# A change to a kernel

A Trainium2 kernel in Tile. Each change is traced through the code before it is run; then its result is given, and at the end why.

## The inputs

From the reference program:

~~~python
D_MODEL = 1024
BATCH = 1
SEQ = 512
DEPTH = 1
CHUNK = 64
EPS = 1e-6
D_A = D_MODEL
CONV_A = 3
D_B = D_MODEL
LRU_HEADS = 16
LRU_BW = D_B // LRU_HEADS
CONV_B = 4
LRU_C = 8.0
D_C = D_MODEL
RWKV_HEAD = 64
RWKV_HEADS = D_C // RWKV_HEAD
R_W = 64
R_A = 64
R_V = 32
R_G = 128
LNX_EPS = RWKV_HEAD * 1e-5
D_FF = 4 * D_MODEL
N_BRANCH = 3
COLS_A = 3 * D_A
COLS_B = 2 * D_B
COLS_GATE = N_BRANCH * D_MODEL
COLS_C = 3 * D_C + R_W + R_A + R_G
N_IN = COLS_A + COLS_B + COLS_GATE + COLS_C
kernel_name = "hybrid_conv_rglru_rwkv7_block"
_drawn_inputs = setup_inputs
def setup_inputs(seed: int = 0) -> dict:
    key = jax.random.key(seed)
    ks = iter(jax.random.split(key, 48))
    L = DEPTH
    def nrm(shape, scale):
        return jax.random.normal(next(ks), shape, jnp.float32) * scale
    def uni(shape, lo, hi):
        return jax.random.uniform(next(ks), shape, jnp.float32, lo, hi)
    rad = uni((L, D_B), 0.9, 0.999)
    lru_a_param = jnp.log(jnp.expm1(-jnp.log(rad)))
    LV = max(L - 1, 0)
    return {
        "x": nrm((BATCH, SEQ, D_MODEL), 1.0),
        "norm1_g": 1.0 + nrm((L, D_MODEL), 0.05),
        "w_in": nrm((L, D_MODEL, N_IN), D_MODEL ** -0.5),
        "merge_b": nrm((L, COLS_GATE), 0.01),
        "conv_a_w": nrm((L, CONV_A, D_A), CONV_A ** -0.5),
        "lru_conv_w": nrm((L, CONV_B, D_B), CONV_B ** -0.5),
        "lru_conv_b": nrm((L, D_B), 0.01),
        "lru_wa": nrm((L, LRU_HEADS, LRU_BW, LRU_BW), LRU_BW ** -0.5),
        "lru_ba": nrm((L, D_B), 0.01),
        "lru_wi": nrm((L, LRU_HEADS, LRU_BW, LRU_BW), LRU_BW ** -0.5),
        "lru_bi": nrm((L, D_B), 0.01),
        "lru_a_param": lru_a_param,
        "rwkv_mu": uni((L, COLS_C), 0.0, 1.0),
        "rwkv_w0": uni((L, D_C), -6.0, 1.0),
        "rwkv_w2": nrm((L, R_W, D_C), 0.1 * R_W ** -0.5),
        "rwkv_a0": nrm((L, D_C), 0.1),
        "rwkv_a2": nrm((L, R_A, D_C), 0.1 * R_A ** -0.5),
        "rwkv_g2": nrm((L, R_G, D_C), R_G ** -0.5),
        "rwkv_kk": 0.85 + nrm((L, D_C), 0.05),
        "rwkv_ka": 1.0 + nrm((L, D_C), 0.05),
        "rwkv_rk": nrm((L, RWKV_HEADS, RWKV_HEAD), 0.1),
        "rwkv_lnx_g": 1.0 + nrm((L, D_C), 0.05),
        "rwkv_lnx_b": nrm((L, D_C), 0.01),
        "rwkv_v0": 1.0 + nrm((LV, D_C), 0.1),
        "rwkv_v1": nrm((LV, D_MODEL, R_V), D_MODEL ** -0.5),
        "rwkv_v2": nrm((LV, R_V, D_C), 0.1 * R_V ** -0.5),
        "w_out": nrm((L, D_MODEL, D_MODEL), D_MODEL ** -0.5),
        "norm2_g": 1.0 + nrm((L, D_MODEL), 0.05),
        "mlp_w1": nrm((L, D_MODEL, D_FF), D_MODEL ** -0.5),
        "mlp_w2": nrm((L, D_FF, D_MODEL), D_FF ** -0.5),
        "final_g": 1.0 + nrm((D_MODEL,), 0.05),
    }
def setup_inputs(seed=0):
    import zlib
    import numpy as np
    out = dict(_drawn_inputs(seed))
    spreads = {}
    factors = {'merge_b': 8.0,
     'lru_conv_b': 8.0,
     'lru_ba': 173.692,
     'lru_bi': 64.0,
     'rwkv_w2': 8.0,
     'rwkv_a0': 5.036,
     'rwkv_a2': 5.255,
     'rwkv_kk': 4.772,
     'rwkv_ka': 4.207,
     'rwkv_lnx_g': 4.028,
     'rwkv_lnx_b': 29.548}
    for name, (base, spread) in spreads.items():
        noise = np.random.default_rng([zlib.crc32(name.encode()), seed]).standard_normal(out[name].shape)
        drawn = base * np.exp(spread * noise) if base else spread * noise
        out[name] = __import__('jax').numpy.asarray(drawn.astype(out[name].dtype))
    for name, factor in factors.items():
        out[name] = (out[name] * factor).astype(out[name].dtype)
    return out
~~~

## The kernel

This version passes the check below. Parts that the changes do not touch are left out, as marked.

~~~python
from contextlib import ExitStack
import numpy as np
import concourse.bass as bass
import concourse.tile as tile
from concourse import mybir
from concourse._compat import with_exitstack
F32 = mybir.dt.float32
F32R = mybir.dt.float32r
I32 = mybir.dt.int32
AF = mybir.ActivationFunctionType
ALU = mybir.AluOpType
AX = mybir.AxisListType.X
PSUM = bass.MemoryType.PSUM
DRAM = bass.MemoryType.DRAM
P = 128
OFF, OFFS, OFFP = 160, 20, 30
CP, CPV, CPI, CPC, CPN = 150, 20, 0, 20, 5
HOT = 6000
N_LA, N_TT, NINV, NG_T, N_LOAD = 8, 1, 24, 4, 6
N_KRV = 22
FILL = {1: (4, 13, 5), 2: (36, 13, 5), 3: (4, 13, 5)}
R0, R1, R2, R3 = 0.85, 0.8, 0.85, 1.6
NWARM = 2
NL, AHEAD = 3, 4
NPAIR, NPS = 16, 8
S = 512
AL, ALM = 256, 2048
D = 1024
KT = 8
NG = 4
NC = 8
L = 64
FF = 4096
NF = FF // P
EPS = 1e-6
LNX_EPS = 64e-5
CW = 0.6065306597126334
GELU_C = 1.5957691216057308
RSQ = 1597463007.0
PAR_N = ["mu_k", "mu_r", "kk", "ka", "rk", "w0", "a0"]
PAR_Q = ["ba", "bi", "mga", "mgb", "mgc", "mu_v", "ca0", "ca1", "ca2", "lc0", "lc1", "lc2", "lc3",
         "lcb", "ap", "lg", "lb"]
PAR = PAR_N + PAR_Q + ["n1", "n2"]
PI = {n: i for i, n in enumerate(PAR)}
HEADS = tuple((x, h) for x in range(8) for h in (1, 0))
def perm_q(q):
    g, h = q // 2, q % 2
    return np.concatenate([np.arange(64) + 64 * (4 * g + 2 * jj + h) for jj in range(2)])
PERM = np.concatenate([perm_q(q) for q in range(8)])
C_B, C_C, C_X, C_XB, C_GB, C_GA = 0, 1024, 2048, 3072, 4096, 5120
C_R, C_K, C_V, C_LR = 8192, 9216, 10240, 11264
def chunk_plan():
    cols, names = [], {}
    def add(name, c):
        names[name] = len(cols)
        cols.append(c)
# ... lines 57 to 71 left out
COLS, CN = chunk_plan()
@with_exitstack
def block_kernel(ctx, tc, xt, win, par, mulr, sw, wout, w1, w2, fg, cst, eyes, out):
    nc = tc.nc
    v, ac, gp, pe, sy = nc.vector, nc.scalar, nc.gpsimd, nc.tensor, nc.sync
    def tt(o, a, b, op):
        return v.tensor_tensor(out=o, in0=a, in1=b, op=op)
    def stt(o, a, s, b, op0, op1):
        return v.scalar_tensor_tensor(out=o, in0=a, scalar=s, in1=b, op0=op0, op1=op1)
    def ts2(o, a, s1, s2, op0, op1):
        return v.tensor_scalar(out=o, in0=a, scalar1=s1, scalar2=s2, op0=op0, op1=op1)
    MUL, ADD, SUB, MAX = ALU.mult, ALU.add, ALU.subtract, ALU.max
    def f(t):
        return t.bitcast(F32)
    cp = ctx.enter_context(tc.tile_pool(name="cp", bufs=1))
    wp = ctx.enter_context(tc.tile_pool(name="wp", bufs=2))
    dp = ctx.enter_context(tc.tile_pool(name="dp", bufs=1, space=DRAM))
    ident = cp.tile([P, P], F32, name="ident")
    bd = cp.tile([P, P], F32R, name="bd")
    mask = cp.tile([P, P], F32, name="mask")
    part = cp.tile([P, len(PAR), KT], F32, name="part")
    mul = cp.tile([P, 2], F32, name="mul")
    epst = cp.tile([P, 1], F32, name="epst")
    x2d = dp.tile([4, P, D], F32, name="x2d")
    pv = lambda n, j: part[:, PI[n], j:j + 1]
    def load_w(src):
        with tc.high_priority(offset=OFF):
            w = new_w()
            sy.dma_start(w[0], src)
            split_w(w, slice(0, D))
            return w
    def new_w():
        return (wp.tile([P, D], F32, tag="raw", name="raw", bufs=2),
                wp.tile([P, D], F32R, tag="whi", name="whi", bufs=3, align_bytes=AL),
                wp.tile([P, D], F32R, tag="wlo", name="wlo", bufs=3, align_bytes=AL))
    def split_w(w, sl):
        raw, hi, lo = w
        ac.copy(hi[:, sl], raw[:, sl])
        tt(lo[:, sl], raw[:, sl], f(hi[:, sl]), SUB)
    def load_half(w, src, i):
        sl = slice(i * S, (i + 1) * S)
        sy.dma_start(w[0][:, sl], src[:, sl])
        split_w(w, sl)
    def wslice(w, kt):
        sl = slice(kt * P, (kt + 1) * P)
        return w[1][:, sl], w[2][:, sl]
    def split(pool, src, tag, rows=slice(0, P), bufs=None):
        th, tl = tag if type(tag) is tuple else (tag + "h", tag + "l")
        hi = pool.tile([P, S], F32R, tag=th, name=th, bufs=bufs)
        lo = pool.tile([P, S], F32R, tag=tl, name=tl, bufs=bufs)
        ac.copy(hi[rows], src)
        tt(lo[rows], src, f(hi[rows]), SUB)
        return hi, lo
    def mm3(ps, wh, wl, xh, xl, start=True, stop=True):
        pe.matmul(ps, wh, xh, start=start, stop=False)
        pe.matmul(ps, wh, xl, start=False, stop=False)
        pe.matmul(ps, wl, xh, start=False, stop=stop)
    def pin(n, mm):
        if not n:
            mm()
            return
        with tc.high_priority(offset=HOT):
            m = mm()
        if m is not None:
            tc.keep_in_program_order(m)
    def rsqrt(x, y, t):
        ts2(y.bitcast(I32), x.bitcast(I32), -0.5, RSQ, MUL, ADD)
        for _ in range(3):
            tt(t, x, y, MUL)
            stt(t, t, -0.5, y, MUL, MUL)
            stt(y, t, 1.5, y, ADD, MUL)
    def rsqrt_rows(pool, o, ps, low, scale=1.0):
        w = pool.tile([P, S], F32, tag="rqw", name="rqw")
        q = pool.tile([P, 3, 16], F32, tag="rqq", name="rqq")
        v.transpose(w, ps)
        wv = w.rearrange("p (b j) -> p b j", j=32)[:, :, 0]
        if scale == 1.0:
            v.tensor_scalar(out=q[:, 0], in0=wv, scalar1=low, scalar2=None, op0=MAX)
        else:
            ts2(q[:, 0], wv, scale, low, MUL, ADD)
        rsqrt(q[:, 0], q[:, 1], q[:, 2])
        v.transpose(o, q[:, 1].unsqueeze(2).to_broadcast([P, 16, 32]))
    ht_ctx = ExitStack()
    htp = ht_ctx.enter_context(tc.tile_pool(name="htp", bufs=1, side="right"))
    hh = htp.tile([P, KT, S], F32R, name="hh", align_bytes=AL)
    hl = htp.tile([P, KT, S], F32R, name="hl", align_bytes=AL)
    ps = ExitStack()
    pp = ps.enter_context(tc.tile_pool(name="pp", bufs=3, space=PSUM))
    pm = ps.enter_context(tc.tile_pool(name="pm", bufs=2, space=PSUM))
    pc = ps.enter_context(tc.tile_pool(name="pc", bufs=1, space=PSUM))
    pro_ctx = ExitStack()
    pro = pro_ctx.enter_context(tc.tile_pool(name="pro", bufs=1, side="right"))
    gr_ctx = ExitStack()
    sp = gr_ctx.enter_context(tc.tile_pool(name="sp", bufs=1))
    HT = S // 2
    def bv_tile(q, dt=F32):
        return sp.tile([P, S], dt, tag=f"bv{q}", name="bv" if dt == F32 else "ml", align_bytes=AL)
    BV = [None] * KT
    lgh, lgl = (sp.tile([P, S], F32R, name=n) for n in ("lgh", "lgl"))
    dv = sp.tile([P, 7, KT], F32, name="dv")
    PL = sp.tile([P, NG, 2, NC], F32, name="PL")
    p1_ctx = ExitStack()
    p1 = p1_ctx.enter_context(tc.tile_pool(name="p1", bufs=1))
    xT = p1.tile([P, KT, S], F32, tag="AXt", name="xT")
    xgh_ = [p1.tile([P, 4, S], F32R, tag=t, name="xgh") for t in ("BKT", "Z")]
    xgh = lambda kt: xgh_[kt // 4][:, kt % 4]
    xgl = pro.tile([P, KT, S], F32R, name="xgl", align_bytes=AL)
    rsb = pro.tile([P, S], F32, name="rsb")
    ones = pro.tile([P, P], F32, name="ones")
    zer = p1.tile([P, S], F32, tag="dg", name="zer")
    gp.memset(zer, 0.0)
    gp.memset(ones, 1.0)
    n1t = pro.tile([P, KT], F32, name="n1t")
# ... lines 185 to 187 left out
    for a, n in ((0, 1), (1, 1), (2, 2)):
        sy.dma_start(xT[:, a:a + n], xt[a:a + n].rearrange("k p t -> p k t"))
    load_half(wlr[0], win[CN[("lr", 0)]], 1)
    for a, n in ((4, 2), (6, 2)):
        sy.dma_start(xT[:, a:a + n], xt[a:a + n].rearrange("k p t -> p k t"))
    wlr.append(new_w())
    for i in range(2):
        load_half(wlr[1], win[CN[("lr", 1)]], i)
    gp.memset(epst[:, 0:1], EPS)
    one = cp.tile([P, 1], F32, name="one")
    gp.memset(one, 1.0)
    wu = pc.tile([P, S], F32, tag="pu", name="wu")
    for i in range(NWARM):
        pe.matmul(wu, ones, zer, start=True, stop=True)
    pst = pm.tile([P, S], F32, tag="pm", name="pst")
    warm = pro.tile([P, 1], F32, name="warm")
    ac.activation(warm, epst[:, 0:1], AF.Tanh)
    t_lr0 = pp.tile([P, S], F32, tag="pp", name="pp")
    sqp_ctx = ExitStack()
    sqp = sqp_ctx.enter_context(tc.tile_pool(name="sqp", bufs=1))
    for kt in range(KT):
        sq = (p1 if kt % 2 else sqp).tile([P, S], F32, tag=f"v{kt // 2 % 2}" if kt % 2 else f"sq{kt // 2}", name="sq")
        ac.activation(xgh(kt), xT[:, kt], AF.Copy, scale=n1t[:, kt:kt + 1])
        stt(xgl[:, kt], xT[:, kt], n1t[:, kt:kt + 1], f(xgh(kt)), MUL, SUB)
        with tc.high_priority(offset=OFFP):
            ac.activation(sq, xT[:, kt], AF.Square)
            if kt % 2 == 1:
                tt(sq, sq, sq_, ADD)
# ... lines 216 to 218 left out
    with tc.high_priority(offset=OFFP):
        rsqrt_rows(pro, rsb, pst, EPS, 1.0 / D)
    c0 = pro.tile([P, P], F32, name="c0")
    sy.dma_start(part, par)
    sy.dma_start(mul, mulr)
    sy.dma_start(c0, cst[:, P:2 * P])
    sy.dma_start(ident, cst[:, 0:P])
    sy.dma_start(mask, cst[:, 2 * P:3 * P])
    def pro_scale():
        for kt in range(KT):
            tt(xT[:, kt], xT[:, kt], rsb, MUL)
            ac.activation(hh[:, kt], xT[:, kt], AF.Copy, scale=n1t[:, kt:kt + 1])
            stt(hl[:, kt], xT[:, kt], n1t[:, kt:kt + 1], f(hh[:, kt]), MUL, SUB)
        ac.copy(bd, c0)
    def proj_raw(w, t):
        for kt in range(KT):
            mm3(t, *wslice(w, kt), xgh(kt), xgl[:, kt], start=kt == 0, stop=kt == KT - 1)
    mpd = dp.tile([KT, P, S], F32, name="mpd")
    axd = dp.tile([NC, P, NG, 2, 4, L], F32, name="axd")
    bkd = dp.tile([NC, P, NG, 2, P], F32, name="bkd")
    rtd = dp.tile([NC, P, NG, 2, L], F32, name="rtd")
    ttd = dp.tile([L, NG, NC * 4, L], F32, name="ttd")
    vtd = dp.tile([NC, L, NG, 4, L], F32, name="vtd")
    lad = [dp.tile([P, 32, 32], F32, name=f"lad{p_}") for p_ in range(2)]
    odd = [dp.tile([L, 32, 32], F32, name=f"odd{p_}") for p_ in range(2)]
    smk = p1.tile([P, S], F32, name="smk")
    gp.memset(smk, 1.0)
    gp.memset(smk.rearrange("p (c t) -> p c t", c=NC)[:, :, 0:1], 0.0)
    def proj(name):
        w = load_w(win[CN[name]])
        t = pp.tile([P, S], F32, tag="pp", name="pp")
        for kt in range(KT):
            wh, wl = wslice(w, kt)
            mm3(t, wh, wl, hh[:, kt], hl[:, kt], start=kt == 0, stop=kt == KT - 1)
            if kt % 2 == 1 and kt < KT - 1:
                yield
        return t
    def drain(gen):
        for _ in gen:
            pass
    def shift(pt, mu, omu, o):
        ac.activation(o, pt, AF.Copy, scale=omu)
        stt(o[:, 1:], pt[:, 0:S - 1], mu, o[:, 1:], MUL, ADD)
    sqp_ctx.close()
    pk_ctx = ExitStack()
    pk = pk_ctx.enter_context(tc.tile_pool(name="pk", bufs=1))
    def W(tag, bufs=1):
        return wk.tile([P, S], F32, tag=tag, name=tag, bufs=bufs)
    def WP(tag, bufs=1):
        return pk.tile([P, S], F32, tag=tag, name=tag, bufs=bufs)
    def unscaled(t, tag):
        o = pro.tile([P, S], F32, tag=tag, name=tag)
        tt(o, t, rsb, MUL)
        return o
    t_lr1 = pp.tile([P, S], F32, tag="pp", name="pp")
    proj_raw(wlr[1], t_lr1)
    omul = p1.tile([P, 2], F32, name="omul")
# ... lines 276 to 286 left out
    t_k0 = pp.tile([P, S], F32, tag="pp", name="pp")
    proj_raw(load_w(win[CN[("k", 0)]]), t_k0)
    t_r0 = pc.tile([P, S], F32, tag="pS", name="r0")
    proj_raw(load_w(win[CN[("r", 0)]]), t_r0)
    ac.activation(lr[0:64], lr[0:64], AF.Tanh)
    lws = p1.tile([P, S], F32R, name="lws")
    las = p1.tile([P, S], F32R, name="las")
# ... lines 294 to 297 left out
    with tc.high_priority(offset=OFFS):
        pro_scale()
    lg = WP("rs")
    shift(unscaled(t_lr1, "us1"), mul[:, 1:2], omul[:, 1:2], lg)
    ac.activation(lg, lg, AF.Tanh, scale=0.5)
    ts2(lg, lg, 0.5, 0.5, MUL, ADD)
    ac.copy(lgh, lg)
# ... lines 305 to 311 left out
    t0, t1, t2 = (p1.tile([P, KT], F32, name=f"spt{i}") for i in range(3))
# ... lines 313 to 315 left out
    v.tensor_scalar(out=t1, in0=t0, scalar1=2.0, scalar2=None, op0=ADD)
    v.reciprocal(t1, t1)
    tt(t0, t0, t1, MUL)
    tt(t1, t0, t0, MUL)
    v.tensor_scalar(out=t2, in0=t1, scalar1=1.0 / 19.0, scalar2=None, op0=MUL)
    for n in range(17, 1, -2):
        stt(t2, t2, 1.0 / n, t1, ADD, MUL)
    stt(t2, t2, 1.0, t0, ADD, MUL)
    v.tensor_scalar(out=t1, in0=apv, scalar1=0.0, scalar2=None, op0=MAX)
    stt(t2, t2, 2.0, t1, MUL, ADD)
    v.tensor_scalar(out=dv[:, N4], in0=t2, scalar1=-4.0, scalar2=None, op0=MUL)
    v.tensor_scalar(out=dv[:, P4], in0=t2, scalar1=4.0, scalar2=None, op0=MUL)
    def load_sw(pool, tag, j, a, n):
        raw = wp.tile([P, 2, P], F32, tag="swr", name="swr", bufs=2)
        sy.dma_start(raw[:, 0:n], sw[j, :, a:a + n])
        hi = pool.tile([P, n, P], F32R, tag=tag + "h", name=tag + "h", bufs=1)
        lo = pool.tile([P, n, P], F32R, tag=tag + "l", name=tag + "l", bufs=1)
        ac.copy(hi, raw[:, 0:n])
        m = tt(lo, raw[:, 0:n], f(hi), SUB)
        if tag == "swc":
            tc.keep_in_program_order(m)
        return hi, lo
    def c3(t):
        return t.rearrange("p (c t) -> p c t", c=NC)
    class G:
        pass
    def krv(g, G_):
        G_.AR = pk.tile([P, 2, NC, 2, L], F32, tag="AR", name="AR")
        G_.BK = pk.tile([P, 2, NC, 2, L], F32, tag="BK", name="BK")
        vs = [p1.tile([P, S], F32, tag=f"v{h}", name=f"v{h}") for h in range(2)]
        for jj in range(2):
# ... lines 347 to 353 left out
            sq = WP("a1")
            ac.activation(sq, ks, AF.Square, scale=pv("kk", j))
            sqh, sql = split(pk, sq, "b")
            yield
# ... lines 358 to 361 left out
            pw = pm.tile([P, S], F32, tag="pm", name="pw")
            pe.matmul(pw, swh[:, 0], lws, start=True, stop=False)
            pe.matmul(pw, swl[:, 0], lws, start=False, stop=True)
            sig = WP("a1")
            ac.activation(sig, pw, AF.Tanh, bias=pv("w0", j), scale=0.5)
            ac.activation(sig, sig, AF.Identity, bias=one[:, 0:1])
            pa = pm.tile([P, S], F32, tag="pm", name="pa")
            pe.matmul(pa, swh[:, 1], las, start=True, stop=False)
            pe.matmul(pa, swl[:, 1], las, start=False, stop=True)
            av = WP("a4")
            ac.activation(av, pa, AF.Tanh, bias=pv("a0", j), scale=0.5)
            yield
            pn = pm.tile([P, S], F32, tag="pm", name="pn")
# ... lines 375 to 377 left out
            rsqrt_rows(pk, kk, pn, 1e-24)
            stt(kk, ks, pv("kk", j), kk, MUL, MUL)
            cum = WP("a2")
            v.tensor_tensor_scan(out=cum, data0=smk, data1=sig, initial=0.0, op0=MUL, op1=ADD)
            PP = pk.tile([P, NC, L + 1], F32, tag="PPt", name="PPt")
            gp.memset(PP[:, :, 0:1], 1.0)
            Pt = PP[:, :, 1:L + 1]
            ac.activation(Pt, c3(cum), AF.Exp, scale=-0.5 * CW)
            v.tensor_copy(PL[:, g, jj], PP[:, :, L])
            pinv = WP("a3")
            ac.activation(pinv, cum, AF.Exp, scale=0.5 * CW)
            stt(G_.AR[:, jj, :, 0], c3(kk), -1.0, PP[:, :, 0:L], MUL, MUL)
            tt(G_.AR[:, jj, :, 1], c3(rs), Pt, MUL)
            t_ = WP("a1")
            stt(t_, av, 1.0, kk, ADD, MUL)
            stt(G_.BK[:, jj, :, 0], c3(t_), 0.5, c3(pinv), MUL, MUL)
            kp = WP("a2")
            ac.activation(kp, av, AF.Identity, scale=pv("ka", j), bias=dvp(OKA, j))
            tt(kp, kp, ks, MUL)
            tt(G_.BK[:, jj, :, 1], c3(kp), c3(pinv), MUL)
            if jj == 0:
                rk = [WP(f"rk{h}") for h in range(2)]
            for h in range(2):
                r = slice(64 * h, 64 * h + 64)
                stt(rk[h][64 * jj:64 * jj + 64], rs[r], part[r, PI["rk"], j:j + 1], kp[r], MUL, MUL)
        for jj in range(2):
            for h in range(2):
# ... lines 405 to 413 left out
        for h in range(2):
            pb = pm.tile([P, S], F32, tag="pm", name="pb")
# ... lines 416 to 420 left out
        for b in range(2):
            pt = pm.tile([P, 2, 2, P], F32, tag="pm", name="pV")
# ... lines 423 to 425 left out
            vt = p1.tile([P, 2, 2, P], F32, tag="vt", name="vt", bufs=2)
# ... lines 427 to 432 left out
    def four_banks(name):
        return [pc.tile([P, 4, P], F32, tag=t, name=name) for t in ("pu", "pS", "py")] + \
            [pm.tile([P, 4, P], F32, tag="pm", name=name)]
    def amat(g, G_):
        G_.AX = p1.tile([P, 2, NC, 4, L], F32, tag="AXt", name="AXt")
# ... lines 438 to 461 left out
        BKT = p1.tile([P, NC, 2, P], F32, tag="BKT", name="BKT")
# ... lines 463 to 469 left out
    def inverse(pr):
        Z = p1.tile([P, 2, 32, 32], F32, tag="Z", name="Z")
        la, xt = Z[:, 0], Z[:, 1]
        dg = p1.tile([P, 32, 32], F32, tag="dg", name="dg")
# ... lines 474 to 476 left out
        for _ in range(N_LA):
# ... lines 478 to 487 left out
        for _ in range(N_TT):
# ... lines 489 to 492 left out
        for _ in range(N_TT):
# ... lines 494 to 500 left out
        for _ in range(NINV):
            yield CPI
        for half in range(2):
            pg = pm.tile([P, 16, 32], F32, tag="pm", name="pG")
# ... lines 505 to 510 left out
        for _ in range(NG_T):
            yield 0
        for half in range(2):
            pg = pm.tile([P, 16, 32], F32, tag="pm", name="pT")
# ... lines 515 to 522 left out
    C = {"St": None, "c": 0}
    def load_chunk(c):
        ax = C["ph2"].tile([P, NG, 2, 4, L], F32, tag="ax", name="ax", bufs=2)
        sv = C["ph2"].tile([P, NG, 4, L], F32, tag="sv", name="sv", bufs=2)
        tc_ = C["ph2"].tile([L, NG, 4, L], F32, tag="tc", name="tc", bufs=2)
        rt = C["ph2"].tile([P, 8, L], F32, tag="rt", name="rt", bufs=2)
        bk = C["ph2"].tile([P, 8, P], F32, tag="bk", name="bk", bufs=2)
# ... lines 530 to 540 left out
    def by_tile(t):
        return t.rearrange("p (g j) v -> p g j v", j=2)
    def chain():
        nxt = load_chunk(0)
        for _ in range(N_LOAD):
            yield CPC
        for c in range(NC):
# ... lines 548 to 551 left out
            pu = pc.tile([P, 8, L], F32, tag="pu", name="pu")
            rows = slice(64, 128) if St is None else slice(0, 128)
            if St is not None:
                v.tensor_copy(sv[0:64, :, 0:2], by_tile(St[0:64]))
                ac.copy(sv[0:64, :, 2:4], by_tile(St[64:128]))
# ... lines 557 to 560 left out
            u0 = C["ph2"].tile([L, NG, 4, L], F32, tag="u0", name="u0")
            v.tensor_copy(u0[:, :, 0:2], by_tile(pu[0:64]))
            ac.copy(u0[:, :, 2:4], by_tile(pu[64:128]))
            py = pc.tile([P, 8, L], F32, tag="py", name="py")
            def out_mm(x, h, w, y, first, last, behind):
                pin(behind, lambda: pe.matmul(py[64 * h:64 * h + 64, x], w, y, start=first and x == 0, stop=last,
                                              skip_group_check=True))
            if St is not None:
                for x, h in HEADS:
                    r = slice(64 * h, 64 * h + 64)
# ... lines 571 to 579 left out
            if c < NC - 1:
                pS = pc.tile([P, 8, L], F32, tag="pS", name="pS")
# ... lines 582 to 585 left out
                Sn = C["ph2"].tile([P, 8, L], F32, tag="St", name="St", bufs=2)
                pl = PL.rearrange("p g j c -> p (g j) c")[:, :, c:c + 1].to_broadcast([P, 8, L])
                if St is None:
                    tt(Sn, pS, pl, MUL)
                else:
                    tm = C["ph2"].tile([P, 8, L], F32, tag="Stm", name="Stm")
                    tt(tm, pS, St, ADD)
                    tt(Sn, tm, pl, MUL)
            for n, (x, h) in enumerate(HEADS):
                g, e = x // 2, 2 * h + x % 2
                out_mm(x, h, ax[:, g, 1, e], sv[:, g, e], St is None, True, n or c < NC - 1)
            ac.copy(C["Y"][:, c], py)
            C["St"] = Sn
# ... lines 599 to 603 left out
    def norm(c_lo, c_hi):
        n = 8 * (c_hi - c_lo)
        Y = C["Y"][:, c_lo:c_hi].rearrange("p c x v -> p (c x) v")
        st = C["ph2"].tile([P, 3, 16], F32, tag="gst", name="gst")
# ... lines 608 to 610 left out
        sq = C["ph2"].tile([P, 16, L], F32, tag="ysq", name="ysq")[:, 0:n]
        ac.activation(sq, Y, AF.Square)
        v.tensor_reduce(out=st[:, 1, 0:n], in_=sq, op=ADD, axis=AX)
        ts2(st[:, 1, 0:n], st[:, 1, 0:n], 1.0 / 64, LNX_EPS, MUL, ADD)
        rsqrt(st[:, 1, 0:n], st[:, 2, 0:n], st[:, 0, 0:n])
        tt(Y, Y, st[:, 2, 0:n].unsqueeze(2).to_broadcast([P, n, L]), MUL)
    def fin_m(g):
        ys = [C["ph2"].tile([P, S], F32, tag="ym", name="ym", bufs=2) for _ in range(2)]
        for th in range(2):
            pt = pm.tile([P, 4, P], F32, tag="pm", name="pYt")
# ... lines 621 to 633 left out
    def gate(q):
        yc = wk.tile([P, S], F32, tag="g3", name="yc")
        gp.dma_start(yc, mpd[q])
        gt = wk.tile([P, S], F32, tag="gc", name="gc")
        t = yield from proj(("gc", q))
        ac.activation(gt, t, AF.Tanh, bias=pv("mgc", q), scale=0.5)
        swh, swl = load_sw(wk, "swc", q, 4, 1)
        pg = pm.tile([P, S], F32, tag="pm", name="pg2")
        mm3(pg, swh[:, 0], swl[:, 0], lgh, lgl)
        stt(gt, gt, 1.0, pg, ADD, MUL)
        GQ[q] = gq_tile(q)
        ac.activation(GQ[q], gt, AF.Copy, scale=dvp(HLG, q))
        stt(gt, BV[q], pv("lb", q), gt, ADD, MUL)
        stt(BV[q], gt, 0.5, yc, MUL, ADD)
        yield
    def ab(q):
# ... lines 650 to 652 left out
        u = W("u1")
        ac.activation(u, px, AF.Identity, scale=pv("lc3", q), bias=pv("lcb", q))
        for n in range(3):
            stt(u[:, 1 + n:], px[:, 0:S - 1 - n], pv(f"lc{2 - n}", q), u[:, 1 + n:], MUL, ADD)
        uh, ul = split(wk, u, "u")
        yield
# ... lines 659 to 663 left out
        t = yield from proj(("gatb", q))
        ac.activation(gt, t, AF.Tanh, bias=pv("mgb", q), scale=0.5)
        stt(gt, gt, 1.0, gb, ADD, MUL)
        yield
        cs = W("g1")
# ... lines 669 to 672 left out
        pga = pm.tile([P, S], F32, tag="pm", name="pga")
        mm3(pga, swh[:, 0], swl[:, 0], uh, ul)
        ga = W("u2")
        ac.activation(ga, pga, AF.Tanh, bias=pv("ba", q), scale=0.5)
        pgi = pm.tile([P, S], F32, tag="pm", name="pgi")
        mm3(pgi, swh[:, 1], swl[:, 1], uh, ul)
        gi = W("u3")
        ac.activation(gi, pgi, AF.Tanh, bias=pv("bi", q), scale=0.5)
        stt(u, gi, 1.0, u, ADD, MUL)
        a = W("u4")
        ac.activation(a, ga, AF.Exp, scale=dvp(N4, q), bias=dvp(N4, q))
        ac.activation(ga, ga, AF.Tanh, scale=dvp(P4, q), bias=dvp(P4, q))
        g2 = W("u3")
        ac.activation(g2, gb, AF.Square)
        ac.activation(g2, g2, AF.Copy, scale=0.044715, bias=1.0)
        tt(g2, g2, gb, MUL)
        ac.activation(g2, g2, AF.Tanh, scale=0.5 * GELU_C)
        stt(gb, g2, 1.0, gt, ADD, MUL)
        a2 = W("u5")
        ac.activation(a2, a, AF.Square)
        stt(ga, a2, 1.0, ga, ADD, MUL)
        ac.activation(ga, ga, AF.Sqrt)
        v.memset(ga[:, 0:1], 1.0)
        tt(u, u, ga, MUL)
        h = W("u5")
        v.tensor_tensor_scan(out=h, data0=a, data1=u, initial=0.0, op0=MUL, op1=ADD)
        stt(gb, gb, 0.125, h, MUL, MUL)
        yield
        xs = W("g3")
# ... lines 702 to 704 left out
        y = W("g3")
        ac.activation(y, cs, AF.Copy, scale=pv("ca2", q))
        stt(y[:, 1:], cs[:, 0:S - 1], pv("ca1", q), y[:, 1:], MUL, ADD)
        stt(y[:, 2:], cs[:, 0:S - 2], pv("ca0", q), y[:, 2:], MUL, ADD)
        yield
        bs = W("u3")
# ... lines 711 to 715 left out
        t = yield from proj(("ga", q))
        ac.activation(gt, t, AF.Tanh, bias=pv("mga", q), scale=0.5)
        stt(y, gt, 1.0, y, ADD, MUL)
        stt(gb, y, 0.5, gb, MUL, ADD)
        gp.dma_start(mpd[q], gb)
        yield
    def chainit(*gens):
        for x_ in gens:
            yield from x_
    def weave(crit, fill, r, base=CP):
        acc, cp = 0.0, base
        while True:
            with tc.high_priority(offset=cp):
                c = next(crit, weave)
            if c is weave:
                break
            cp = base if c is None else c
            acc += r
            while acc >= 1.0:
                acc -= 1.0
                next(fill, None)
    M = {}
    wk_ctx = ExitStack()
    wk = wk_ctx.enter_context(tc.tile_pool(name="wk", bufs=1, side="right"))
    GS = [G() for _ in range(NG)]
# ... lines 741 to 743 left out
        for _ in range(lead):
# ... lines 745 to 747 left out
        for _ in krv(g, GS[g]):
# ... lines 749 to 754 left out
        for _ in range(gap):
# ... lines 756 to 771 left out
    C["ph2"] = ph2_ctx.enter_context(tc.tile_pool(name="ph2", bufs=1))
    GQ = [None] * KT
    def gq_tile(q, dt=F32):
        return C["ph2"].tile([P, S], dt, tag=f"gq{q}", name="gq" if dt == F32 else "mh", align_bytes=AL)
    C["Y"] = C["ph2"].tile([P, NC, 8, L], F32, name="Y")
    ss2 = cp.tile([P, 2, 4], F32, name="ss2")
    h2_ctx, xr_ctx = ExitStack(), ExitStack()
    def fill_chain():
# ... lines 780 to 788 left out
        h2p = h2_ctx.enter_context(tc.tile_pool(name="h2p", bufs=1, side="right"))
        M["h2h"] = h2p.tile([P, KT, S], F32R, name="h2h", align_bytes=ALM)
        M["h2l"] = h2p.tile([P, KT, S], F32R, name="h2l", align_bytes=ALM)
        xrp = xr_ctx.enter_context(tc.tile_pool(name="xrp", bufs=1, side="right"))
        M["xrp"] = xrp
        x2T = M["x2T"] = xrp.tile([P, KT, S], F32, name="x2T")
# ... lines 795 to 802 left out
    def w_out_end(mo, acc):
        x2 = M["x2T"][:, mo]
        tt(x2, acc, x2, ADD)
        hi = M["h2h"][:, mo]
        ac.activation(hi, x2, AF.Copy, scale=pv("n2", mo))
        stt(M["h2l"][:, mo], x2, pv("n2", mo), f(hi), MUL, SUB)
    def w_out():
        for mo in range(KT):
            w = load_w(wout[mo])
            acc = pp.tile([P, S], F32, tag="pp", name="acc")
            for q in range(KT):
                mm3(acc, *wslice(w, q), GQ[q], BV[q], start=q == 0, stop=q == KT - 1)
            w_out_end(mo, acc)
    def to_tokens(th):
        for i in (2 * th, 2 * th + 1):
            for half in range(2):
                tp = pm.tile([P, S], F32, tag="pm", name="tp")
# ... lines 820 to 822 left out
                st = M["xrp"].tile([P, S], F32, tag="st", name="st", bufs=2)
                v.tensor_copy(st, tp)
                gp.dma_start(x2d[i, :, half * S:(half + 1) * S], st)
                sj = M["xrp"].tile([P, S], F32, tag="sj", name="sj")
                ac.activation(sj, tp, AF.Square, accum_out=ss2[:, half, i:i + 1])
                yield
    def token_roots(o):
        q = cp.tile([P, 3, 4], F32, name="rsq")
# ... lines 831 to 833 left out
        ones_r = cp.tile([P, P], F32R, name="ones_r")
        ac.copy(ones_r, one.to_broadcast([P, P]))
        dg = M["xrp"].tile([P, 4, P], F32, tag="sj", name="dgr")
        tt(dg, ident.unsqueeze(1).to_broadcast([P, 4, P]), q[:, 1].unsqueeze(2).to_broadcast([P, 4, P]), MUL)
        hi, lo = (M["xrp"].tile([P, S], F32R, tag="st", name=n, bufs=2) for n in ("dgh", "dgl"))
# ... lines 839 to 841 left out
        for _ in range(5):
            yield
        pr = pm.tile([P, S], F32, tag="pm", name="rt")
# ... lines 845 to 854 left out
    NP_ = NPAIR
    HS = S // 2
    with tc.tile_pool(name="mw", bufs=2) as mw, \
            tc.tile_pool(name="apool", bufs=1) as apool, \
            ExitStack() as apool2:
        def half_tiles(p):
            one_ = [apool.tile([P, 2, HS], F32R if p < NPS else F32, tag="ATh", name="ATh", bufs=NP_ + 1,
                               align_bytes=AL)]
            if p < NPS:
                one_.append(apool.tile([P, 2, HS], F32R, tag="ATl", name="ATl", bufs=NPS, align_bytes=AL))
            two_ = ap2.tile([P, 3, HS], F32, name=f"at2_{p}")
            three_ = ap2.tile([P, 2, HS], F32, name=f"at3_{p}")
            return one_, two_, three_
        def mlp1(t, w, beside=None, keep=False):
            for kt in range(KT):
                wh, wl = wslice(w, kt)
                mm3(t, wh, wl, h2h[:, kt], h2l[:, kt], start=kt == 0, stop=kt == KT - 1)
                if beside and (kt) % 2 == 1:
                    next(beside, None)
            if beside and not keep:
                drain(beside)
        AT, ONE = [None] * NP_, [None] * NP_
        rsb = mw.tile([P, S], F32, tag="rsb", name="rsb2", bufs=1)
        def relu2_row(fi, t):
            r = mw.tile([P, S], F32, tag="r", name="r")
            stt(r, t, 0.0, rsb, MAX, MUL)
            p, odd_ = fi // 2, fi % 2
            if not odd_:
                AT[p] = half_tiles(p)
            t1_, t2_, t3_ = AT[p]
            a12, s2, a22, s3, s4 = t2_[:, 0], t2_[:, 1], t2_[:, 2], t3_[:, 0], t3_[:, 1]
            rv = (r[:, 0:HS], r[:, HS:S])
            if not odd_:
                ONE[p] = mw.tile([P, 2, HS], F32, tag="one", name="one", bufs=1) if p < NPS else t1_[0]
                ac.activation(ONE[p][:, 0], rv[0], AF.Square)
                ac.activation(s3, rv[1], AF.Square)
            else:
                rr = r.rearrange("p (h t) -> p h t", h=2)
                ac.activation(t2_[:, 0:3:2], rr, AF.Square)
                a11, s1 = ONE[p][:, 0], ONE[p][:, 1]
                tt(s1, s3, a22, SUB)
# ... lines 896 to 902 left out
        for fi in range(NF):
            t = pc.tile([P, S], F32, tag=("pu", "pS", "py")[fi], name="p1") if fi < 3 else \
                pp.tile([P, S], F32, tag="pp", name="p1")
# ... lines 906 to 909 left out
            if fi == 3:
                xr_ctx.close()
                ap2 = apool2.enter_context(tc.tile_pool(name="ap2", bufs=1))
            wait_.append((fi, t))
            if fi >= 3:
                for x_ in wait_:
                    relu2_row(*x_)
                wait_.clear()
        ac.activation(epst, epst, AF.Sqrt)
        gp.memset(epst, EPS)
        h2_ctx.close()
        with tc.tile_pool(name="fin", bufs=1, side="right") as fin:
            xr = fin.tile([P, 4, D], F32, name="xr2")
            bank = lambda pool, tag: pool.tile([P, S], F32, tag=tag, name="acc")
            BX = [bank(pp, "pp"), bank(pp, "pp")]
            BZ = [bank(pp, "pp"), bank(pm, "pm")]
            BY = [bank(pm, "pm"), bank(pc, "pu")]
            BW = [bank(pc, "pS"), bank(pc, "py")]
            begun = set()
            H0, H1 = slice(0, S), slice(S, D)
            def prod(b, xs, ws, last=False, tiles=(0, 1)):
                xh, xl = xs
                wh, wl = ws
                for i in tiles:
                    ms = slice(i * P, (i + 1) * P)
                    for n, (x_, w_) in enumerate(((xh, wh), (xl, wh), (xh, wl))):
                        pe.matmul(b[i], x_[:, ms], w_, start=id(b[i]) not in begun, stop=last and n == 2,
                                  skip_group_check=True)
                        begun.add(id(b[i]))
            def fold(b, i, tok, hs):
                if b is BX and hs is H1:
                    tt(xr[:, tok, hs], xr[:, tok, hs], b[i], SUB)
                else:
                    tt(xr[:, tok, hs], b[i], xr[:, tok, hs], ADD)
            def spare(shape, name, dt=F32R):
                return apool.tile(shape, dt, tag="ATl", name=name, bufs=NPS, align_bytes=AL)
            def parts(raw, tag, n):
                hi, lo = (spare([P, n, HS], tag + t) if n == 2 else
                          fin.tile([P, n, HS], F32R, tag=tag + t, name=tag + t, bufs=2, align_bytes=AL)
                          for t in "hl")
                ac.copy(hi, raw)
                tt(lo, raw, f(hi), SUB)
                return [(hi[:, k], lo[:, k]) for k in range(n)]
            def two(w):
                return (w[1][:, H0], w[2][:, H0]), (w[1][:, H1], w[2][:, H1])
            nraw = [0]
            def new_w2():
                nraw[0] += 1
                raw = fin.tile([P, D], F32, tag="raw", name="raw") if nraw[0] % 3 == 0 else \
                    wp.tile([P, D], F32, tag="raw", name="raw", bufs=2)
                return (raw,) + tuple(wp.tile([P, D], F32R, tag=t, name=t, bufs=3, align_bytes=AL)
                                      for t in ("whi", "wlo"))
            TT_ = [None] * NP_
            ev = lambda p: 2 * p
            od_ = lambda p: 2 * p + 1
            def prep1(p):
                with tc.high_priority(offset=OFF):
                    w = new_w2()
                    sy.dma_start(w[0], w2[ev(p)])
                    TT_[p] = mw.tile([P, S], F32, tag="r", name="T") if p < 2 else \
                        mw.tile([P, S], F32, tag="one", name="T", bufs=1) if p == 2 else \
                        apool.tile([P, S], F32, tag="ATh", name="T", bufs=NP_ + 1, align_bytes=AL)
                    tt(TT_[p], w[0][:, H1], w[0][:, H0], ADD)
                    ac.copy(w[1][:, H0], w[0][:, H0])
                    tt(w[2][:, H0], w[0][:, H0], f(w[1][:, H0]), SUB)
                    ac.copy(w[1][:, H1], TT_[p])
                    tt(w[2][:, H1], TT_[p], f(w[1][:, H1]), SUB)
                    if p >= NPS:
                        return w, parts(AT[p][0][0], "a2", 2)
                    h_, l_ = AT[p][0]
                    return w, [(h_[:, k], l_[:, k]) for k in range(2)]
            def prep2(p):
                with tc.high_priority(offset=OFF):
                    w = new_w2()
                    sy.dma_start(w[0][:, H0], w2[od_(p)][:, H0])
                    T = TT_[p]
                    tt(w[0][:, H1], w[0][:, H0], T, ADD)
                    split_w(w, slice(0, D))
                    th, tl = spare([P, S], "th"), spare([P, S], "tl")
                    ac.copy(th, T)
                    tt(tl, T, f(th), SUB)
                    return w, (th, tl), parts(AT[p][1], "a3", 3)
            def prep3(p):
                with tc.high_priority(offset=OFF):
                    w = new_w2()
                    sy.dma_start(w[0][:, H0], w2[od_(p)][:, H1])
                    sy.dma_start(w[0][:, H1], w2[ev(p)][:, H1])
                    tt(w[0][:, H1], w[0][:, H0], w[0][:, H1], ADD)
                    split_w(w, slice(0, D))
                    return w, parts(AT[p][2], "a2", 2)
            def sum2(p):
                if p < NP_:
                    gp.dma_start(TT_[p], w2[od_(p)][:, H1], accum_op=ADD)
            for p in range(NP_):
                w, a_ = prep1(p)
                w0, w1_ = two(w)
                if p % 2 == 0 and p // 2 < 4:
                    sy.dma_start(xr[:, p // 2], x2d[p // 2])
                prod(BX, a_[0], w0, p == NP_ - 1)
                prod(BZ, a_[1], w1_, p == NP_ - 1)
            with tc.high_priority(offset=OFF):
                for i in range(2):
                    fold(BX, i, i, H0)
                    fold(BZ, i, 2 + i, H1)
            for p in range(AHEAD):
                sum2(p)
            for p in range(NP_):
                sum2(p + AHEAD)
                w, t_, a_ = prep2(p)
                w0, w1_ = two(w)
                prod(BY, a_[0], w0, p == NP_ - 1)
                prod(BW, a_[2], w1_, p == NP_ - 1)
                prod(BX, a_[1], t_, p == NP_ - 1)
            with tc.high_priority(offset=OFF):
                for i in range(2):
                    fold(BX, i, i, H1)
                    fold(BY, i, i, H0)
                    fold(BW, i, 2 + i, H0)
            fgt = [fin.tile([P, S], F32, tag="a3h", name="fgt", bufs=2, align_bytes=AL) for _ in range(2)]
            late = []
            for p in range(NP_):
                if p == NP_ // 2:
                    for t, hs in zip(fgt, (H0, H1)):
                        sy.dma_start(t, fg[:, hs].to_broadcast([P, S]))
                w, a_ = prep3(p)
                w0, w1_ = two(w)
                if p < NP_ - NL:
                    prod(BZ, a_[1], w0)
                else:
                    late.append((a_[1], w0))
                prod(BX, a_[0], w1_, p == NP_ - 1)
            with tc.high_priority(offset=OFF):
                for i in range(2):
                    for hs in (H0, H1):
                        fold(BX, i, 2 + i, hs)
            def finish(i, b):
                ss = fin.tile([P, 2], F32, tag="fss", name="fss", bufs=2)
                sd = fin.tile([P, 2], F32, tag="fsd", name="fsd", bufs=2)
                x0, x1 = xr[:, i, H0], xr[:, i, H1]
                o0 = spare([P, S], "x0f", F32)
                ac.activation(spare([P, S], "fj", F32), x0, AF.Square, accum_out=ss[:, 0:1])
                gp.tensor_tensor(out=o0, in0=x0, in1=fgt[0], op=MUL)
                if b is not None:
                    tt(x1, b, x1, ADD)
                ac.activation(spare([P, S], "fj", F32), x1, AF.Square, accum_out=ss[:, 1:2])
                tt(sd[:, 0:1], ss[:, 0:1], ss[:, 1:2], ADD)
                ac.activation(sd[:, 1:2], sd[:, 0:1], AF.Sqrt, bias=epst[:, 0:1], scale=1.0 / D)
                v.reciprocal(sd[:, 0:1], sd[:, 1:2])
                stt(x1, x1, sd[:, 0:1], fgt[1], MUL, MUL)
                sy.dma_start(out[i, :, S:D], x1)
                ac.activation(o0, o0, AF.Copy, scale=sd[:, 0:1])
                ac.dma_start(out[i, :, 0:S], o0)
            for i in range(2):
                finish(2 + i, None)
            for i in range(2):
                for n, (xs, ws) in enumerate(late):
                    prod(BZ, xs, ws, n == NL - 1, (i,))
                finish(i, BZ[i])
        ps.close()
def pack(inp):
    g = {k: np.ascontiguousarray(np.asarray(a)) for k, a in inp.items()}
    z = {}
    z["xt"] = g["x"].reshape(S, D).T.reshape(KT, P, S)
    win = g["w_in"][0]
    cols = np.concatenate(COLS)
    z["win"] = win[:, cols].reshape(KT, P, len(COLS), P).transpose(2, 1, 0, 3).reshape(len(COLS), P, 1024)
    nat = lambda a: a.reshape(KT, P).T
    per = lambda a: a[PERM].reshape(KT, P).T
    mu = g["rwkv_mu"][0]
    vecs = {"mu_k": mu[1024:2048], "mu_r": mu[0:1024], "kk": g["rwkv_kk"][0], "ka": g["rwkv_ka"][0],
            "w0": g["rwkv_w0"][0], "a0": g["rwkv_a0"][0], "rk": g["rwkv_rk"][0].reshape(-1),
            "mu_v": mu[2048:3072], "ap": g["lru_a_param"][0], "lcb": g["lru_conv_b"][0],
            "ba": g["lru_ba"][0], "bi": g["lru_bi"][0], "lg": g["rwkv_lnx_g"][0],
            "lb": g["rwkv_lnx_b"][0], "mga": g["merge_b"][0][0:1024],
            "mgb": g["merge_b"][0][1024:2048], "mgc": g["merge_b"][0][2048:3072],
            "n1": g["norm1_g"][0], "n2": g["norm2_g"][0]}
    for i in range(3):
        vecs[f"ca{i}"] = g["conv_a_w"][0, i]
    for i in range(4):
        vecs[f"lc{i}"] = g["lru_conv_w"][0, i]
    z["par"] = np.stack([(per if n in PAR_Q else nat)(vecs[n]) for n in PAR], axis=1)
    z["mulr"] = mu[3072:3328].reshape(2, P).T
    sw = np.zeros((8, P, 5, P), np.float32)
    g2 = g["rwkv_g2"][0][:, PERM]
    for j in range(8):
        js = slice(j * P, (j + 1) * P)
        sw[j, 0:64, 0] = g["rwkv_w2"][0][:, js]
        sw[j, 64:128, 0] = g["rwkv_w2"][0][:, js]
        sw[j, 0:64, 1] = g["rwkv_a2"][0][:, js]
        sw[j, 64:128, 1] = g["rwkv_a2"][0][:, js]
        sw[j, :, 4] = g2[:, js]
        for jj in range(2):
            hd = PERM[j * P + 64 * jj] // 64
            r = slice(64 * jj, 64 * jj + 64)
            sw[j, r, 2, r] = g["lru_wa"][0, hd]
            sw[j, r, 3, r] = g["lru_wi"][0, hd]
    z["sw"] = sw
    z["wout"] = g["w_out"][0][PERM].reshape(KT, P, KT, P).transpose(2, 1, 0, 3).reshape(KT, P, 1024)
    z["w1"] = g["mlp_w1"][0].reshape(KT, P, NF, P).transpose(2, 1, 0, 3).reshape(NF, P, 1024)
    z["w2"] = g["mlp_w2"][0].reshape(NF, P, 1024)
    z["fg"] = g["final_g"].reshape(1, D)
    cst = np.zeros((P, 3, P), np.float32)
    idx = np.arange(P)
    cst[:, 0] = np.eye(P)
    cst[:, 1] = (idx[:, None] // 64) == (idx[None] // 64)
    s_, t_ = idx[:, None] % 64, idx[None] % 64
    cst[:, 2] = np.where(idx[None] < 64, s_ < t_, s_ <= t_)
    z["cst"] = cst.reshape(P, 3 * P)
    z["eyes"] = np.tile(np.eye(32, dtype=np.float32).reshape(1, 1024), (P, 1))
    return {k: np.ascontiguousarray(a, dtype=a.dtype) for k, a in z.items()}
_NAMES = ["xt", "win", "par", "mulr", "sw", "wout", "w1", "w2", "fg", "cst", "eyes"]
def kernel(**inputs):
# ... lines 1122 to 1126 left out
    for n in _NAMES:
        a = z[n]
        arrays[f"in_{n}"] = a
        args.append(nc.dram_tensor(f"in_{n}", a.shape, mybir.dt.from_np(a.dtype), kind="ExternalInput").ap())
    o = nc.dram_tensor("out_0", (4, P, D), F32, kind="ExternalOutput").ap()
# ... lines 1132 to 1136 left out
~~~

## The check

Each version is built for the chip and then run in the instruction-level simulator with its race detector on. The run must end, and the outputs must be finite and agree with the reference within bounds. A version can fail by a data race, a semaphore race, a deadlock, NaN or inf, wrong values, a read of memory that it has not written, or a refusal by the build. The simulator fills memory that was never written with NaN and refuses most reads of bytes that still belong to an earlier tile. Tile gives a tile its slot at its first write; tiles of one tag take their slots in the order in which the code first writes them, while other ready work may be reordered; a deadlock over slots is found when the kernel is built.

## Change 1, to the kernel above

~~~diff
--- before.py
+++ after.py
@@ -1000,6 +1000,27 @@
             def sum2(p):
                 if p < NP_:
                     gp.dma_start(TT_[p], w2[od_(p)][:, H1], accum_op=ADD)
+            sums = [fin.tile([P, 2], F32, name="fss") for _ in range(4)]
+            x0f = [None] * 4
+            def first(i, o):
+                x0f[i] = o
+                junk = mw.tile([P, S], F32, tag="one", name="fj", bufs=1)
+                ac.activation(junk, xr[:, i, H0], AF.Square, accum_out=sums[i][:, 0:1])
+                gp.tensor_tensor(out=o, in0=xr[:, i, H0], in1=fgt[0], op=MUL)
+            def second(i, b):
+                ss, x1, o = sums[i], xr[:, i, H1], x0f[i]
+                sd = fin.tile([P, 2], F32, tag="fsd", name="fsd", bufs=2)
+                if b is not None:
+                    tt(x1, b, x1, ADD)
+                junk = mw.tile([P, S], F32, tag="one", name="fj", bufs=1)
+                ac.activation(junk, x1, AF.Square, accum_out=ss[:, 1:2])
+                tt(sd[:, 0:1], ss[:, 0:1], ss[:, 1:2], ADD)
+                ac.activation(sd[:, 1:2], sd[:, 0:1], AF.Sqrt, bias=epst[:, 0:1], scale=1.0 / D)
+                v.reciprocal(sd[:, 0:1], sd[:, 1:2])
+                stt(x1, x1, sd[:, 0:1], fgt[1], MUL, MUL)
+                sy.dma_start(out[i, :, S:D], x1)
+                ac.activation(o, o, AF.Copy, scale=sd[:, 0:1])
+                ac.dma_start(out[i, :, 0:S], o)
             for p in range(NP_):
                 w, a_ = prep1(p)
                 w0, w1_ = two(w)
@@ -1031,6 +1052,9 @@
                 if p == NP_ // 2:
                     for t, hs in zip(fgt, (H0, H1)):
                         sy.dma_start(t, fg[:, hs].to_broadcast([P, S]))
+                if p == NP_ // 2 + 2:
+                    for i in range(2):
+                        first(i, mw.tile([P, S], F32, tag="r", name="x0f"))
                 w, a_ = prep3(p)
                 w0, w1_ = two(w)
                 if p < NP_ - NL:
@@ -1042,29 +1066,14 @@
                 for i in range(2):
                     for hs in (H0, H1):
                         fold(BX, i, 2 + i, hs)
-            def finish(i, b):
-                ss = fin.tile([P, 2], F32, tag="fss", name="fss", bufs=2)
-                sd = fin.tile([P, 2], F32, tag="fsd", name="fsd", bufs=2)
-                x0, x1 = xr[:, i, H0], xr[:, i, H1]
-                o0 = spare([P, S], "x0f", F32)
-                ac.activation(spare([P, S], "fj", F32), x0, AF.Square, accum_out=ss[:, 0:1])
-                gp.tensor_tensor(out=o0, in0=x0, in1=fgt[0], op=MUL)
-                if b is not None:
-                    tt(x1, b, x1, ADD)
-                ac.activation(spare([P, S], "fj", F32), x1, AF.Square, accum_out=ss[:, 1:2])
-                tt(sd[:, 0:1], ss[:, 0:1], ss[:, 1:2], ADD)
-                ac.activation(sd[:, 1:2], sd[:, 0:1], AF.Sqrt, bias=epst[:, 0:1], scale=1.0 / D)
-                v.reciprocal(sd[:, 0:1], sd[:, 1:2])
-                stt(x1, x1, sd[:, 0:1], fgt[1], MUL, MUL)
-                sy.dma_start(out[i, :, S:D], x1)
-                ac.activation(o0, o0, AF.Copy, scale=sd[:, 0:1])
-                ac.dma_start(out[i, :, 0:S], o0)
             for i in range(2):
-                finish(2 + i, None)
+                first(2 + i, spare([P, S], "x0f", F32))
+            for i in range(2):
+                second(2 + i, None)
             for i in range(2):
                 for n, (xs, ws) in enumerate(late):
                     prod(BZ, xs, ws, n == NL - 1, (i,))
-                finish(i, BZ[i])
+                second(i, BZ[i])
         ps.close()
 def pack(inp):
     g = {k: np.ascontiguousarray(np.asarray(a)) for k, a in inp.items()}
~~~

### Trace

1. The hunks in diff order.
 - (a) After `sum2`: `sums`, four tiles made by `fin.tile([P, 2], F32, name="fss")` with no tag and no `bufs`; a list `x0f`; and two functions. `first(i, o)` touches junk in `mw` tag `one`, `xr[:, i, H0]`, `fgt[0]` and `sums[i][:, 0:1]`. `second(i, b)` touches `sums[i]`, `x0f[i]`, `b` where it is given, `fsd`, junk tag `one`, `xr[:, i, H1]`, `fgt[1]`, `epst` and `out`.
 - (b) At `p == NP_ // 2 + 2`, i.e. p = 10 of the third loop, `first(0)` and `first(1)` run with outputs in `mw` tag `r`.
 - (c) `finish` goes. `first(2)` and `first(3)` use `spare` (tag `ATl`), then come `second(2)`, `second(3)`, the late products of token 0, `second(0)`, the late products of token 1, `second(1)`.

2. Hunk (a), names. `fgt` is assigned below the definitions of `first` and `second`, but both are closures, called first at p = 10, after `fgt = [...]` has run. `sy.dma_start(t, fg...)` at p = 8 writes both `fgt` tiles before the p = 10 reads in code order, so Tile records the dependency. `epst` is set by `gp.memset(epst, EPS)` before. Each name has its writer.

3. Hunk (b), data. Are `xr[:, 0, H0]` and `xr[:, 1, H0]` final at p = 10? The first folds do `fold(BX, i, i, H0)`, the second group does `fold(BY, i, i, H0)`. The last folds touch tokens `2 + i` only, and BZ goes to H1. So H0 of tokens 0 and 1 is complete before the third loop, and the sum of squares is right. For tokens 2 and 3, H0 gets BX in the last fold and `first(2 + i)` stands after it. H1 of 2 and 3 likewise; H1 of 0 and 1 gets BZ in `second(i, BZ[i])`. The values hold.

4. Tag `r` in `mw`, two slots. Earlier tenants: the relu rows `r`, then `TT_[0]` and `TT_[1]`. The last reads of `TT_[0]` and `TT_[1]` are in `prep2(0)` and `prep2(1)` (`tt(w[0][:, H1], ..., T, ADD)`, `ac.copy(th, T)`, `tt(tl, T, f(th), SUB)`). Those precede the third loop, so both slots come free for the two x0f tiles, each [P, 512] F32, the same size. No further `r` tile follows, so holding both to the end blocks nobody.

5. Tag `one` in `mw`, one slot. Tenants: `ONE[p]`, then `TT_[2]`, last read in `prep2(2)`; then junk. In code order the junk tiles are first(0), first(1), first(2), first(3), second(2), second(3), second(0), second(1). Each junk tile is written by one activation and never read, so each releases after that single instruction. [P, 512] F32 equals [P, 2, 256] F32 in bytes. By itself this chain only serializes, but it fixes an order: second(0)'s junk follows first(1)'s junk.

6. `sums`. How many slots do the four tiles have? Pool `fin` is opened with `bufs=1`. No tag is given. The tag then comes from a name. The passing code shows which: `half_tiles` makes `two_ = ap2.tile([P, 3, HS], F32, name=f"at2_{p}")` in a pool with `bufs=1`, sixteen calls from the same variable, and all sixteen stay live until `prep3`. That could only work if the distinct `name` gives distinct slots. Likewise `lad{p_}`, `spt{i}` and the `lgh`/`lgl` pair each carry separate names. Here all four have the one name `"fss"`. Taken from the variable instead, the tag would also be shared by the four. On either reading the four tiles share one tag with one slot of 8 bytes per partition. The removed code had asked for `tag="fss", bufs=2`, and each tile there was finished within a single `finish`.

7. Lifetimes over that one slot, by hand.
 - first(0): `accum_out=sums[0][:, 0:1]` is the first write of sums[0]; it takes the slot at p = 10.
 - first(1): `accum_out=sums[1][:, 0:1]` needs the slot. It waits for the release of sums[0].
 - sums[0] has its last accesses in second(0): `accum_out=ss[:, 1:2]`, then `tt(sd[:, 0:1], ss[:, 0:1], ss[:, 1:2], ADD)`. The release depends on all accessors, so it comes after that add.

8. Could the scheduler run second(0) ahead of first(1), so that the wait resolves? The Square in second(0) writes a junk tile of tag `one`. Tiles of one tag are first written in code order, and first(1)'s junk is earlier. That junk's only write is the very activation of first(1) that needs the slot of sums[1]. Therefore:
 - first(1)'s Square waits for the release of sums[0];
 - that release waits for second(0)'s Square;
 - second(0)'s Square waits for the junk of first(1), which is the first(1) Square itself.
 The cycle is closed. The same closes through tag `fsd`: second(0)'s `sd` follows those of second(2) and second(3), and second(2) needs sums[2], which follows sums[1] in the `fss` slot. No reordering breaks it.

9. Remaining places, briefly. `spare` tiles tagged `ATl`: only two x0f there now instead of eight x0f/fj, so the eight slots have less pressure. `gp.tensor_tensor` reads `xr` and `fgt`, both SBUF, and writes SBUF; the Trainium skill's PSUM page bars GpSimd only from PSUM, so the operand is legal. `tt(x1, b, x1, ADD)` in `second` has one PSUM input, as VectorE allows. `sd` has two slots and is short-lived. Space: 8 bytes per partition before padding, in one slot where the removed code had two, and no new large tile, so there is no growth.

10. Weighing. The data flow, the operand rules and the `r`, `one` and `ATl` slots hold. The one fault is that four simultaneously live `sums` tiles share a single slot while their last readers come after the next tile's first write. It holds on every order the scheduler may choose, and a deadlock over slots is found at build, before any value is computed. The remaining doubt is whether unnamed-tag tiles of equal name might get separate slots, which neither the stated default tag nor the passing code's distinct names support. The forecast is a deadlock found by the build.

Verdict before the run: it deadlocks (chance of passing: 5 in 100).

### Result

The version deadlocked.

~~~text
DeadlockException: Deadlock detected!
Tile fss_7953 (needed by I-9148, InstActivation from kernel.py::1008) is waiting for a slot of tag 'fss' (without tag= or offset=, a tile's tag is its name) of pool 'fin' (bufs=1); all of that tag's slots are held by fss_7952.
If the tiles on a line above must be live at the same time, raise bufs= for their tag or give some of them another tag.
  line 1141, in kernel: with tile.TileContext(nc) as tc:
~~~

## Trying a fix

Steps 6 to 8 found this fault: `fss_7952` is the first `sums` tile, holding the only slot of tag `fss` in `fin` (bufs=1), and `fss_7953` is the second, first written by the Square that I-9148 names. All four sums need storage at once.

~~~diff
--- before.py
+++ after.py
@@ -1001,5 +1001,6 @@
                 if p < NP_:
                     gp.dma_start(TT_[p], w2[od_(p)][:, H1], accum_op=ADD)
-            sums = [fin.tile([P, 2], F32, name="fss") for _ in range(4)]
+            fss = fin.tile([P, 4, 2], F32, name="fss")
+            sums = [fss[:, i] for i in range(4)]
             x0f = [None] * 4
             def first(i, o):
~~~

One tile of 32 bytes per partition holds all four pairs in disjoint columns, so no Square waits for a slot that `second` must release. Its data bytes exceed the failing pool's 8 by 24. Tag `ATl` is the remaining count: six slots for the late products plus two for `x0f` make eight, and `second` asks for none. Tags `r`, `one` and `fsd` release in code order. A hidden fault elsewhere is the main doubt. Chance of passing: 90 in 100.

The patched version passed the check.

The run confirms the cause and the capacity: one tile with four column pairs passed, though it was not run on a chip. The patch cures the fault and gives up nothing of the change. Read literally, "no Square waits for a slot that `second` must release" is false: in tag `one`, the Square of `second(3, ...)` waits for the `junk` of `second(2, ...)`. It holds for the slot of `sums`.

## Why change 1 failed

The message states the rule that decides the case: a tile made without `tag=` or `offset=` takes its name as tag, and tiles of one tag share the slots that its pool or its own `bufs=` gives them. Before the change, `finish` made its tile with `tag="fss"` and `bufs=2` and had finished with it by the end of the same call, so a later call never waited for a read that came after its own first write.

On a chip. The build stops while the instructions are being ordered, so no program exists and nothing reaches a chip.

The trace in hindsight. The forecast was right, and by the real cause. Steps 6 to 8 decided it.

Two supporting details are false, and neither touches the forecast. Step 6 says that all sixteen `two_` tiles stay live until `prep3`, but `prep2` reads them last, through `parts(AT[p][1], "a3", 3)`; `prep3` reads `three_`. Step 9 counts eight x0f/fj tiles before the change, but each of the four `finish` calls made one x0f and two fj, which is twelve.

Step 6 left open whether the tag comes from the name or from the variable; the message settles the name. Step 10's doubt about separate slots for equal names is settled as well. No deciding step rested on left-out lines, and the patched version showed no second fault.

To carry over. When a change moves a tile's last read past the first write of a later tile of the same tag, count the slots of that tag against the tiles that must be live at once. A tile made without `tag=` or `offset=` takes its name as tag, so such tiles of equal name in a bufs=1 SBUF or PSUM pool share one slot unless they give their own `bufs=`.
